# Two-layer hybrid mixer and mixture-of-experts network over 512 tokens

A Trainium2 kernel in Tile, and a series of changes to it. Each change is traced through the code, then its result is given.

`build` runs two layers, each with a `mixer` phase in the `mx` pool and a `moe` phase in the `mo` pool, on activations `xT` that keep features on partitions and tokens in the free dimension. Weights stream through rotating SBUF slots by `wblock` on the sync DMA queue, and `dense` multiplies operands split into high and low parts with three matmuls per `k`. Norm statistics come from ScalarE squares that TensorE sums into four 32-partition strips of `pst`; `rstd` transposes and adds the strips, and `rsqrt` runs on VectorE. Router logits accumulate in `prt`, `route` turns them token-major and picks two experts per token, and `experts` gathers tokens with one-hot matmuls, runs the experts in pairs and adds the combined result to `xT`. Accesses to each tile are tracked, and the waits between engines and the reuse of slots follow from that.

## The inputs

The reference program's inputs, by name, type and shape:

~~~text
x: float32 [1, 256, 1024]
c: float32 [1, 1024]
ctx: float32 [1, 256, 1024]
c_ctx: float32 [1024]
w_mod: float32 [2, 1024, 6144]
b_mod: float32 [2, 6144]
g_mix: float32 [2, 1024]
g_ffn: float32 [2, 1024]
w_in: float32 [2, 1024, 5280]
conv_w: float32 [2, 4, 512]
conv_b: float32 [2, 512]
lru_wa: float32 [2, 2, 8, 64, 64]
lru_ba: float32 [2, 2, 512]
lru_wi: float32 [2, 2, 8, 64, 64]
lru_bi: float32 [2, 2, 512]
lru_lambda: float32 [2, 2, 512]
mla_gq: float32 [2, 256]
mla_wuq: float32 [2, 256, 768]
mla_gkv: float32 [2, 128]
mla_wukv: float32 [2, 128, 1024]
gqa_gq: float32 [2, 64]
gqa_gk: float32 [2, 64]
w_branch: float32 [2, 3, 512, 1024]
w_out: float32 [2, 1024, 1024]
moe_wg: float32 [2, 1024, 4]
moe_bg: float32 [2, 4]
moe_we: float32 [2, 1024, 32]
moe_be: float32 [2, 32]
moe_w1: float32 [2, 32, 1024, 256]
moe_w3: float32 [2, 32, 1024, 256]
moe_w2: float32 [2, 32, 256, 1024]
g_final: float32 [1024]
~~~

## The kernel

This version passes the check below. Parts that the changes do not touch are left out, as marked.

~~~python
import math
import numpy as np
import concourse.bass as bass
import concourse.tile as tile
from concourse import mybir
F32 = mybir.dt.float32
F32R = mybir.dt.float32r
BF16 = mybir.dt.bfloat16
I32 = mybir.dt.int32
AF = mybir.ActivationFunctionType
ALU = mybir.AluOpType
AX = mybir.AxisListType.X
PSUM = bass.MemoryType.PSUM
D, SEQ, CTX, DEPTH = 1024, 256, 256, 2
EPS = 1e-6
CAP = 64
NE = 32
W_BLOCKS = [(0, 256), (256, 256), (512, 160), (672, 256), (928, 256), (1184, 256),
            (1440, 256), (1696, 256), (1952, 256)] + [(2208 + 256 * i, 256) for i in range(12)]
W_OFF = {}
_o = 0
for _c, _n in W_BLOCKS:
    W_OFF[_c] = (_o, _n)
    _o += 8 * _n
CI, CPM, CPG, CON, COH, CTR, CRT, CIO, CSL = 0, 128, 256, 384, 416, 448, 576, 1600, 1856
NC = 1872 + 32
SGM, SGF, SCW, SCB, SBA, SBI, SLM, SGQ, SGKV, SHQ, SHK, SBM, SBR, SWR = (
    0, 8, 16, 32, 36, 44, 52, 60, 62, 63, 64, 65, 113, 114)
NS = 114 + 8 * 36
class Net:
    def __init__(self, tc, ap, dbg=None):
        self.tc, self.nc, self.ap, self.dbg = tc, tc.nc, ap, dbg or {}
        self.fallback, self.nw, self.na = True, 3, (19, 20)
        self.wcnt = self.nx = 0
        self.nb1 = 16
    def ps(self, tag, shape=(128, 512), dt=F32, name=None):
        return self.pp.tile(list(shape), dt, tag=tag, name=name or "ps_" + tag)
    def tiny(self, shape, dt=F32, name="ty"):
        return self.ty.tile(list(shape), dt, name=name)
    def tiny1(self, shape, dt=F32, name="ty"):
        return self.ty1.tile(list(shape), dt, name=name)
    def dump(self, name, ap):
        if name in self.dbg:
            self.nc.sync.dma_start(self.dbg[name], ap)
    def mark(self, name, ins):
        if hasattr(self, "marks"):
            self.marks.append((name, ins.ins.name))
    def dumpi(self, name, i, ap):
        if name in self.dbg:
            self.nc.sync.dma_start(self.dbg[name][:, i, :], ap)
    def wblock(self, src, shape):
        n = self.wcnt % (self.nw + self.nx)
        self.wcnt += 1
        if n < self.nw:
            t = self.wp.tile([128, 2048], F32, tag="w", name="wblk")
        else:
            t = self.mo.tile([128, 2048], F32, tag="wx", name="wblk", bufs=self.nx)
        n = int(np.prod(shape))
        v = t[:, :n]
        if len(shape) == 2:
            v = v.rearrange("p (a b) -> p a b", b=shape[1])
        elif len(shape) == 3:
            v = v.rearrange("p (a b c) -> p a b c", b=shape[1], c=shape[2])
        if src is not None:
            self.nc.sync.dma_start(v, src)
        return v
    def win(self, l, c):
        off, n = W_OFF[c]
        return self.wblock(self.ap["w_in"][l, :, off:off + 8 * n].rearrange("p (k c) -> p k c", c=n), (8, n))
    def rsqrt(self, out, ms, shape):
        v = self.nc.vector
        y, t = out, self.tiny(shape, name="nt")
        v.tensor_scalar(y.bitcast(I32), ms.bitcast(I32), -0.5, 1597463007.0, op0=ALU.mult, op1=ALU.add)
        for _ in range(3):
            v.tensor_tensor(t, y, y, op=ALU.mult)
            v.scalar_tensor_tensor(t, t, -0.5, ms, op0=ALU.mult, op1=ALU.mult)
            v.scalar_tensor_tensor(y, t, 1.5, y, op0=ALU.add, op1=ALU.mult)
    def bcast_rows(self, ps, cols):
        for t, c in enumerate(cols):
            self.nc.tensor.transpose(ps[:, 128 * t:128 * t + 128], c, self.ident)
    def stat(self, p, j, off, T):
        sq = self.sqp.tile([128, 512], F32, tag="sq", name="sq")
        self.nc.scalar.activation(sq[:, :T], self.xT[:, j, off:off + T], AF.Square)
        q = j % 4
        self.nc.tensor.matmul(p[32 * q:32 * q + 32, :T], self.ones32, sq[:, :T], start=j < 4, stop=j >= 4)
    def rows(self):
        return self.sqp.tile([128, 512], F32, tag="rows", name="rows")
    def rstd(self, p, T, rows=None):
        nc, TT = self.nc, T // 128
        if rows is None:
            rows = self.rows()
            nc.vector.tensor_copy(rows[:, :T], p[:, :T])
        pc = self.ps("t", (128, 4, 128))
        for t in range(TT):
            nc.tensor.transpose(pc[:, t, :], rows[:, 128 * t:128 * t + 128], self.ident)
        ss = self.tiny([128, TT], name="ss")
        nc.vector.reduce_sum(ss, pc[:, :TT, :].rearrange("p t (c r) -> p t c r", r=32)[:, :, :, 0], axis=AX)
        ms = self.tiny([128, TT], name="ms")
        nc.vector.tensor_scalar(ms, ss, 1.0 / D, EPS, op0=ALU.mult, op1=ALU.add)
        r = self.tiny([128, TT], name="rs")
        self.rsqrt(r, ms, [128, TT])
        return r
    def rstd_b(self, r, T):
        pb = self.ps("m")
        self.bcast_rows(pb, [r[:, t:t + 1].to_broadcast([128, 128]) for t in range(T // 128)])
        return pb
    def norm(self, pb, off, T, G, SH, j, out):
        nc = self.nc
        for s in range(T // 256):
            r = 1 - s if T == 512 else 0
            c = slice(256 * s, 256 * s + 256)
            nc.vector.scalar_tensor_tensor(out[:, c], self.xT[:, j, off:off + T][:, c], G[:, j, r:r + 1], pb[:, c],
                                           op0=ALU.mult, op1=ALU.mult)
            nc.scalar.activation(out[:, c], out[:, c], AF.Identity, bias=SH[:, j, r:r + 1])
    def norm_split(self, pb, G, SH, j, hi, lo):
        nc = self.nc
        t = self.sqp.tile([128, 512], F32, tag="sq", name="hf")
        for s in range(2):
            c, sh = slice(256 * s, 256 * s + 256), SH[:, j, 1 - s:2 - s]
            nc.vector.scalar_tensor_tensor(t[:, c], self.xT[:, j, c], G[:, j, 1 - s:2 - s], pb[:, c],
                                           op0=ALU.mult, op1=ALU.mult)
            if j % 2:
                nc.scalar.activation(hi[:, c], t[:, c], AF.Identity, bias=sh)
                nc.vector.scalar_tensor_tensor(lo[:, c], t[:, c], sh, hi[:, c].bitcast(F32),
                                               op0=ALU.add, op1=ALU.subtract)
            else:
                nc.scalar.activation(t[:, c], t[:, c], AF.Identity, bias=sh)
        if j % 2 == 0:
            self.split(t, hi, lo, nc.gpsimd)
    def split(self, src, hi, lo, eng=None):
        self.nc.scalar.activation(hi, src, AF.Copy)
        if eng is None:
            self.nc.vector.tensor_tensor(lo, src, hi.bitcast(F32), op=ALU.subtract)
        else:
            self.gtt(lo, src, hi.bitcast(F32), ALU.subtract)
    def gtt(self, out, a, b, op):
        self.nc.gpsimd.tensor_tensor(out, a, b, op=op)
    def gcopy(self, out, a):
        self.nc.gpsimd.tensor_scalar(out, a, 1.0, None, op0=ALU.mult)
    def wsplit(self, w, c0, nk, m=128, eng=None):
        parts = []
        for k0 in range(0, nk, 4):
            t = self.mx.tile([128, 2, 4, 128], F32R, tag="sp", name="spl")
            hi, lo = t[:, 0, :, :m], t[:, 1, :, :m]
            self.split(w[:, k0:k0 + 4, c0:c0 + m], hi, lo, eng)
            parts += [(hi[:, k], lo[:, k]) for k in range(4)]
        return parts
    def dense(self, p, w, x, cs, first=True, last=True, mark=None):
        nk = len(x)
        for k in range(nk):
            (hi, lo), (xh, xl) = w[k], x[k]
            i = self.nc.tensor.matmul(p, hi, xh[:, cs], start=first and k == 0, stop=False)
            if k == 0 and mark:
                self.mark(mark, i)
            self.nc.tensor.matmul(p, hi, xl[:, cs], start=False, stop=False)
            self.nc.tensor.matmul(p, lo, xh[:, cs], start=False, stop=last and k == nk - 1)
    def gr(self, tag, name, dt=F32, shape=(128, 512)):
        return self.mx.tile(list(shape), dt, tag=tag, name=name)
    def gl(self, tag, name, dt=F32):
        return self.mx.tile([128, self.Tq], dt, tag="b" if tag == "a" and self.Tq == 256 else tag, name=name)
    def mod_steps(self, l, b):
        st = {}
        def step(k):
            if k == 0:
                st["p"] = self.ps("d")
            p = st["p"]
            w = self.wblock(self.ap["w_mod"][l, 128 * k:128 * k + 128, 2048 * b:2048 * b + 2048], (2048,))
            for c in range(4):
                self.nc.tensor.matmul(p[32 * c:32 * c + 32, :], self.csil[:, k, :], w[:, 512 * c:512 * c + 512],
                                      start=k == 0, stop=k == 7)
            if k == 7:
                self.mod_end(l, b, p)
        return [lambda k=k: step(k) for k in range(8)]
    def mod_first(self, l):
        nc, st = self.nc, {}
        def step(h, k2):
# ... lines 177 to 207 left out
            m = self.sqp.tile([128, 512], F32, tag="rows", name="mrow")
# ... lines 209 to 221 left out
    def mod_end(self, l, b, p):
        nc = self.nc
        m = self.sqp.tile([128, 512], F32, tag="rows", name="mrow")
# ... lines 225 to 256 left out
    def gain(self, sc, g):
        for r in range(2):
            self.nc.vector.scalar_tensor_tensor(sc[:, :, r], sc[:, :, r], 1.0, g, op0=ALU.add, op1=ALU.mult)
    def proj(self, tag, w, c0, m, cs, hT, mark=None, xs=None):
        p = self.ps(tag)
        self.dense(p[:m, cs], self.wsplit(w, c0, 8, m), hT, xs or cs, mark=mark)
        return p
    def mixer(self, l, pb):
# ... lines 265 to 270 left out
        L, A, Z = slice(lo, 512), slice(0, 512), slice(0, Tq)
# ... lines 272 to 282 left out
        def xsplit(kh, i):
            return self.wsplit(w[i // 2][:, 4 * kh:4 * kh + 4], 128 * (i % 2), 4)
# ... lines 285 to 291 left out
        def domods(n):
            for _ in range(min(n, len(mods))):
                mods.pop(0)()
        bd = []
        for i in range(4):
            t = self.mx.tile([128, 4, 128], F32, tag="z" if full else "a", name="bd")
# ... lines 298 to 319 left out
        wuq = self.mx.tile([128, 2, 768], F32, tag="wuq", name="wuq")
        nc.sync.dma_start(wuq, ap["mla_wuq"][l].rearrange("(k p) c -> p k c", p=128))
        wukv = self.mx.tile([128, 1024], F32, tag="wukv", name="wukv")
# ... lines 323 to 325 left out
        def lru(i2):
            A_, G_ = {}, {}
            T = self.gr("lt", "lt", F32, (128, 4, 512))
# ... lines 329 to 362 left out
        def sq_of(p, cs):
            q = self.sqp.tile([128, 512], F32, tag="sq", name="sqn")
            s.activation(q[:, cs], p[:, cs], AF.Square)
            return q
        def tok_major(rows, parts):
            pc = self.ps("t", (128, 4, 128))
            for t in range(4):
                n = parts(t)
                if n:
                    nc.tensor.transpose(pc[:, t, :n], rows[:n, 128 * t:128 * t + 128], self.ident[:n, :n])
            return pc
        def rope_in(x, n, perm, cs, sn, eng):
            pr = self.ps("m")
            nc.tensor.matmul(pr[:n, :256], perm[:n, :n], x[:n], start=True, stop=True)
            a = self.sqp.tile([128, 512], F32, tag="sq", name="ra")
            v.tensor_tensor(a[:n, :256], pr[:n, :256], sn[:n], op=ALU.mult)
            if eng is v:
                v.tensor_tensor(x[:n], x[:n], cs[:n], op=ALU.mult)
            else:
                self.gtt(x[:n], x[:n], cs[:n], ALU.mult)
            v.tensor_tensor(x[:n], x[:n], a[:n, :256], op=ALU.add)
# ... lines 384 to 390 left out
        rows = self.sqp.tile([128, 512], F32, tag="rows", name="rows")
# ... lines 392 to 420 left out
        def gates(i2):
            w = self.win(l, 928 + 256 * i2)
            for i in (2 * i2, 2 * i2 + 1):
                p = self.proj("acc", w, 128 * (i % 2), 128, L, hT)
                a, x = self.gl("z", "ga"), self.gl("gt", "gx")
                s.activation(x, p[:, L], AF.Copy)
                s.activation(a, p[:, L], AF.Square, scale=0.044715 ** 0.5)
                v.scalar_tensor_tensor(a, a, 1.0, x, op0=ALU.add, op1=ALU.mult)
                s.activation(a, a, AF.Tanh, scale=0.7978845608028654)
                v.scalar_tensor_tensor(a, a, 1.0, x, op0=ALU.add, op1=ALU.mult)
                gel.append(a)
# ... lines 432 to 468 left out
        def softmax(pS, n, rs):
            nb = self.tiny([128, 1], name="nb")
            v.reduce_max(nb, pS[:, :n], axis=AX, negate=True)
            v.tensor_tensor(nb, nb, rs, op=ALU.mult)
            P = self.gr("a", "P")
            sm_ = self.tiny([128, 1], name="sm")
            s.activation(P[:, :n], pS[:, :n], AF.Exp, bias=nb, scale=rs, accum_out=sm_)
            r = self.tiny([128, 1], name="r")
            v.reciprocal(r, sm_)
            v.tensor_scalar(P[:, :n], P[:, :n], r, None, op0=ALU.mult)
            return P
        def attend(qk, vcols, po, rs):
            for st in range(t0 // 2, 2):
# ... lines 482 to 491 left out
                for c2 in range(nk // 256):
                    PT = []
# ... lines 494 to 508 left out
        def y_split(ys):
            out = []
            for i in range(4):
                hi, lw = self.gl("y", "yh", F32R), self.gl("y", "yl", F32R)
                self.split(ys[:, i], hi, lw)
                out.append((hi, lw))
            return out
        steps = [(0, j) for j in range(8)]
        def fill(y, n):
            for _ in range(n):
                b, j = steps.pop(0)
                merge(b, j, y)
                domods(-(-len(mods) // (24 - 8 * b - j)))
# ... lines 522 to 528 left out
        for i in range(4):
# ... lines 530 to 536 left out
            V = self.gr("a", "V", F32, (128, 4, 128))
# ... lines 538 to 542 left out
            QT = [self.gl("a", "QT") for _ in range(2)]
            KT = KTs[i % 2]
# ... lines 545 to 568 left out
        rows = self.sqp.tile([128, 512], F32, tag="rows", name="rows")
# ... lines 570 to 593 left out
        for i in range(4):
# ... lines 595 to 599 left out
            s.activation(x, p[:, L], AF.Identity, scale=self.gqs[l][:, 2:3])
            nc.tensor.matmul(pa[32 * i:32 * i + 32, L], self.onesh, q[:, L], start=True, stop=True)
            gq.append(x)
        rows = self.sqp.tile([128, 512], F32, tag="rows", name="rows")
        v.tensor_copy(rows[:, L], pa[:, L])
        pc = tok_major(rows, lambda t: 128 if t >= t0 else 0)
        ms = self.tiny([128, 4, 8], name="qms")
        v.tensor_scalar(ms[:, t0:].rearrange("p t (c r) -> p t c r", r=2),
                        pc[:, t0:, :].rearrange("p t (c r) -> p t c r", r=32)[:, :, :, 0:2],
                        1.0 / 64, EPS, op0=ALU.mult, op1=ALU.add)
        qrs = self.tiny([128, 4, 8], name="qrs")
        self.rsqrt(qrs[:, t0:], ms[:, t0:], [128, 4 - t0, 8])
        pv_ = self.ps("t", (128, 4, 128))
        for t in range(4):
            nc.tensor.transpose(pv_[:, t, :], gvT[:, 128 * t:128 * t + 128], self.ident)
        gv = self.gr("a", "gv", F32, (128, 4, 128))
        s.activation(gv, pv_, AF.Copy)
        for i in range(4):
            rope_in(gq[i][:, Tq - 256:], 128, self.permG, self.cosG, self.sinG, g)
        steps += [(1, j) for j in range(8)]
        y2 = self.gr("lt", "y2", F32, (128, 4, Tq))
        for i in range(4):
            po = self.ps("o")
            kv = i // 2
            qk = []
            for hh in range(2):
                q = self.gl("a", "qs", F32R)
                r, o = slice(64 * hh, 64 * hh + 64), slice(64 - 64 * hh, 128 - 64 * hh)
                self.split(gq[i][r], q[r], q[o])
                qk.append([(q, kh[kv]), (q[r], kl[kv][r])])
            attend(qk, lambda c, hh: gv[:, c, 64 * kv:64 * kv + 64], po, lambda t, hh: qrs[:, t, 2 * i + hh:2 * i + hh + 1])
            v.tensor_copy(y2[:, i], po[:, L])
# ... lines 632 to 634 left out
        fill(y2, 8)
        domods(99)
        T2 = 512 if l == 0 else 256
        x2 = 512 - T2
        pst, prt = self.ps("m"), self.ps("o")
        def tail(j):
            self.stat(pst, j, x2, T2)
            for r in range(T2 // 256):
                nc.tensor.matmul(prt[:36, 256 * r:256 * r + 256], self.wrg[l][:, 1 - r if T2 == 512 else 0, j, :],
                                 self.xT[:, j, x2 + 256 * r:x2 + 256 * r + 256], start=j + r == 0, stop=j == 7,
                                 skip_group_check=True)
        for j in range(8):
            if j % 2 == 0:
                w = self.wblock(ap["w_out"][l, :, 2048 * (j // 2):2048 * (j // 2) + 2048]
                                .rearrange("p (k c) -> p k c", c=256), (8, 256))
            p = self.proj("acc", w, 128 * (j % 2), 128, L, zs, f"wo{j}", Z)
            self.residual(j, p, lo, Tq, lo, M[:, 16:24, :])
            if j:
                tail(j - 1)
        tail(7)
        return pst, prt
    def residual(self, j, p, plo, T, xlo, G):
        for s in range(T // 256):
            x = self.xT[:, j, xlo + 256 * s:xlo + 256 * s + 256]
            r = 1 if xlo + 256 * s < 256 else 0
            self.nc.vector.scalar_tensor_tensor(x, p[:, plo + 256 * s:plo + 256 * s + 256], G[:, j, r:r + 1], x,
                                                op0=ALU.mult, op1=ALU.add)
    def route(self, l, p, rs, T):
        nc = self.nc
        v, s, g = nc.vector, nc.scalar, nc.gpsimd
        TT = T // 128
        lt = self.sqp.tile([128, 512], F32, tag="rows", name="lgT")
        s.activation(lt[:36, :T], p[:36, :T], AF.Copy)
        pt = self.ps("t", (128, 4, 128))
        for t in range(TT):
            nc.tensor.transpose(pt[:, t, :36], lt[:36, 128 * t:128 * t + 128], self.ident[:36, :36])
        Lg = self.tiny1([128, TT, 36], name="Lg")
        for t in range(TT):
            r = (1 if t < 2 else 0) if T == 512 else 0
            v.scalar_tensor_tensor(Lg[:, t, :], pt[:, t, :36], rs[:, t:t + 1], self.rrow[l][:, r, :],
                                   op0=ALU.mult, op1=ALU.add)
        gl, el = Lg[:, :, 0:4], Lg[:, :, 4:36]
        def b(x, n):
            return x[:, :, None].to_broadcast([128, TT, n])
        def io(n):
            return self.iota[:, None, :n].to_broadcast([128, TT, n])
        def first(eq, n, nm):
            cand = self.tiny1([128, TT, n], name=nm + "c")
            v.scalar_tensor_tensor(cand, eq, -64.0, io(n), op0=ALU.mult, op1=ALU.add)
            i = self.tiny1([128, TT], name=nm + "i")
            v.tensor_reduce(i, cand, axis=AX, op=ALU.min)
            oh = self.tiny1([128, TT, n], name=nm + "o")
            v.tensor_tensor(oh, cand, b(i, n), op=ALU.is_equal)
            return i, oh
# ... lines 689 to 702 left out
        v.tensor_tensor(tmp, el.rearrange("p t (g e) -> p t g e", e=8), goh[:, :, :, None].to_broadcast([128, TT, 4, 8]),
                        op=ALU.mult)
        es = self.tiny1([128, TT, 8], name="es")
        v.reduce_sum(es, tmp.rearrange("p t g e -> p t e g"), axis=AX)
        m1 = self.tiny1([128, TT], name="m1")
        v.reduce_max(m1, es, axis=AX)
        d1 = self.tiny1([128, TT, 8], name="d1")
        v.tensor_tensor(d1, es, b(m1, 8), op=ALU.subtract)
        eq1 = self.tiny1([128, TT, 8], name="eq1")
        v.tensor_scalar(eq1, d1, 0.0, None, op0=ALU.is_ge)
# ... lines 713 to 719 left out
        kp = self.mo.tile([128, 4, TT], F32, tag="kp", name="kp")
# ... lines 721 to 727 left out
        ek = self.mo.tile([128, 2, TT], F32, tag="ek", name="ek")
        for k, i in enumerate((i1, i2)):
            v.scalar_tensor_tensor(ek[:, k, :], gi, 8.0, i, op0=ALU.mult, op1=ALU.add)
        v.tensor_scalar(ek, ek, 576.0, None, op0=ALU.add)
# ... lines 732 to 742 left out
        rk = self.mo.tile([128, 2, TT], F32, tag="rk", name="rk")
# ... lines 744 to 749 left out
        mci = self.mo.tile([128, 1], I32, tag="mci", name="mci")
        v.tensor_scalar(mci, mc, -0.498, None, op0=ALU.add)
        return kp, ek, rk, mci
    def keys(self, kp, ek, rk, T):
        nc, TT = self.nc, T // 128
        v = nc.vector
        a = self.tiny([128, 2, TT], name="ka")
        v.tensor_scalar(a, rk, 0.0, -1e6, op0=ALU.is_lt, op1=ALU.mult)
# ... lines 758 to 762 left out
        kr = self.mo.tile([128, 4, T], F32, tag="krow", name="krow")
        for i in range(4):
            p = self.ps("t")
            self.bcast_rows(p, [kp[:, i, t:t + 1].to_broadcast([128, 128]) for t in range(TT)])
            nc.scalar.activation(kr[:, i, :T], p[:, :T], AF.Copy)
        return kr
    def experts(self, l, T, xlo, hh, kp, krow):
        nc = self.nc
        v, s, g = nc.vector, nc.scalar, nc.gpsimd
        TT = T // 128
        GF = self.modT[l][:, 40:48, :]
        ap = self.ap
        XG, W, H, CB, OB = {}, {}, {}, {}, {}
        def load(P):
            def blk(n, e, k):
                return self.wblock(ap[n][l, e].rearrange("(p k) f -> p k f", k=k), (k, 2048 // k))
            es = (2 * P, 2 * P + 1)
            W[P] = [[blk(n, e, k) for e in es] for n, k in (("moe_w1", 8), ("moe_w3", 8), ("moe_w2", 2))]
        def gather(q):
            kq = self.tiny([128, 2, TT], name="kq")
            v.tensor_scalar(kq, kp[:, 0:2, :], float(-256 * q), None, op0=ALU.add)
            G = self.mo.tile([128, TT, 256], F32R, tag="G", name="G", bufs=1)
            for t in range(TT):
                v.tensor_scalar(G[:, t, :], self.iota, kq[:, 0, t:t + 1], None, op0=ALU.is_equal)
                v.scalar_tensor_tensor(G[:, t, :], self.iota, kq[:, 1, t:t + 1], G[:, t, :].bitcast(F32),
                                       op0=ALU.is_equal, op1=ALU.add)
            xg = self.mo.tile([128, 8, 256], F32, tag="xg", name="xg", bufs=2)
            for j2 in range(4):
                p = self.ps("acc", (128, 2, 256))
                for jj in range(2):
                    j = 2 * j2 + jj
                    n = 0
                    for part in range(2):
                        for t in range(TT):
                            nc.tensor.matmul(p[:, jj, :], hh[part][:, t, j, :], G[:, t, :],
                                             start=n == 0, stop=n == 2 * TT - 1)
                            n += 1
                s.activation(xg[:, 2 * j2:2 * j2 + 2, :], p, AF.Copy)
            XG[q] = xg
        def combiner(P):
            sid = self.sid[:, P:P + 1]
            Cp = self.mo.tile([128, T], F32R, tag="C", name="C", bufs=4)
            v.tensor_scalar(Cp[:, :T], krow[:, 0, :T], sid, None, op0=ALU.is_equal)
            v.scalar_tensor_tensor(Cp[:, :T], krow[:, 1, :T], sid, Cp[:, :T].bitcast(F32),
                                   op0=ALU.is_equal, op1=ALU.add)
            pw = self.tiny([128, 2], name="pw")
            for k in range(2):
                junk = self.sqp.tile([128, 512], F32, tag="sq", name="junk")
                v.scalar_tensor_tensor(junk[:, :T], krow[:, k, :T], sid, krow[:, 2 + k, :T],
                                       op0=ALU.is_equal, op1=ALU.mult, accum_out=pw[:, k:k + 1])
            pw1 = self.tiny([128, 1], name="pw1")
            v.tensor_scalar(pw1, pw[:, 0:1], pw[:, 1:2], 0.5, op0=ALU.add, op1=ALU.mult)
            CB[P] = Cp, pw1
        def up(P):
            combiner(P)
            xg, ws = XG[P // 2], W[P]
            ph = self.ps("s", (128, 2, 256))
            for w3 in range(2):
                for k in range(8):
                    for i in range(2):
                        c0 = 128 * (P % 2) + 64 * i
                        ii = nc.tensor.matmul(ph[64 * i:64 * i + 64, w3, :], xg[:, k, c0:c0 + 64],
                                              ws[w3][i][:, k, :], start=k == 0, stop=k == 7)
                        if k + i + w3 == 0:
                            self.mark(f"P{P}", ii)
            th = self.mo.tile([128, 256], F32, tag="th", name="th", bufs=2)
            s.activation(th, ph[:, 0, :], AF.Tanh, scale=0.5)
            v.scalar_tensor_tensor(th, th, 1.0, ph[:, 0, :], op0=ALU.add, op1=ALU.mult)
            he = self.mo.tile([128, 256], F32, tag="he", name="he", bufs=2)
            v.scalar_tensor_tensor(he, th, CB[P][1], ph[:, 1, :], op0=ALU.mult, op1=ALU.mult)
            H[P] = he
        def down(P):
            he, ws = H.pop(P), W.pop(P)
            pt = self.ps("t", (128, 2, 128))
            hv = he.rearrange("p (f k) -> p k f", k=2)
            for k in range(2):
                nc.tensor.transpose(pt[:, k, :], hv[:, k, :], self.ident)
            hT = self.mo.tile([128, 2, 128], F32, tag="heT", name="heT", bufs=2)
            v.tensor_copy(hT, pt)
            ob = [self.mo.tile([128, 1024], F32R, tag="ob", name="ob", bufs=6) for _ in range(2)]
            for half in range(2):
                po = self.ps("o" if half == 0 else "m")
                for k in range(2):
                    for i in range(2):
                        nc.tensor.matmul(po[64 * i:64 * i + 64, :], hT[:, k, 64 * i:64 * i + 64],
                                         ws[2][i][:, k, 512 * half:512 * half + 512], start=k == 0, stop=k == 1)
                cs = slice(512 * half, 512 * half + 512)
                self.split(po, ob[0][:, cs], ob[1][:, cs])
            OB[P] = ob
        def combine(Ps, tail=None):
            o, c = [OB.pop(P) for P in Ps], [CB.pop(P) for P in Ps]
            m = 2 * len(Ps)
            for j in range(8):
                p = self.ps("acc")
                for n in range(m):
                    nc.tensor.matmul(p[:, :T], o[n // 2][n % 2][:, 128 * j:128 * j + 128], c[n // 2][0][:, :T],
                                     start=n == 0, stop=n == m - 1)
                self.residual(j, p, 0, T, xlo, GF)
                if tail:
                    tail(j)
# ... lines 863 to 884 left out
    def moe_end(self, l):
# ... lines 886 to 891 left out
        def tail(j):
            for t in range(2):
                nc.tensor.transpose(ps[t][j // 4][:, 128 * (j % 4):128 * (j % 4) + 128],
                                    self.xT[:, j, 256 + 128 * t:384 + 128 * t], self.ident)
        def end():
            ss = self.tiny([128, 2, 2], name="fss")
            for t in range(2):
                for h in range(2):
                    sq = self.sqp.tile([128, 512], F32, tag="sq", name="fsq")
# ... lines 901 to 906 left out
            for t in range(2):
                ot = self.mo.tile([128, 1024], F32, tag="ob", name="ot", bufs=6)
# ... lines 909 to 914 left out
    def moe(self, l, pst, prt):
        nc, tc = self.nc, self.tc
        v, s = nc.vector, nc.scalar
        T = 512 if l == 0 else 256
        xlo = 512 - T
        TT = T // 128
        M = self.modT[l]
        if l == DEPTH - 1:
            self.grow = self.mo.tile([128, D], F32, tag="grow", name="grow")
# ... lines 924 to 930 left out
        hh = [self.mo.tile([128, TT, 8, 128], F32R, tag=f"hh{i}", name=f"hh{i}") for i in range(2)]
        for j4 in range(2):
            hb = [self.mo.tile([128, 2, 512], F32, tag="ob", name="hT2", bufs=6) for _ in range(2)]
# ... lines 934 to 936 left out
            for t in range(TT):
# ... lines 938 to 943 left out
                f = self.sqp.tile([128, 8, 64], F32, tag="sq", name="hraw")
# ... lines 945 to 957 left out
    def build(self):
# ... lines 959 to 962 left out
        with es:
            cp = es.enter_context(tc.tile_pool(name="cp", bufs=1))
            self.ty = es.enter_context(tc.tile_pool(name="ty", bufs=2))
            self.ty1 = es.enter_context(tc.tile_pool(name="ty1", bufs=1))
            sqp = es.enter_context(tc.tile_pool(name="sqp", bufs=1)).tile
            self.sqp = type("SQ", (), {"tile": staticmethod(
                lambda sh, dt, tag, name: sqp(sh, dt, tag=tag, name=name, bufs={"sq": 3, "rows": 1}[tag]))})
            self.wp = es.enter_context(tc.tile_pool(name="wp", bufs=self.nw))
            self.pp = es.enter_context(tc.tile_pool(name="pp", bufs=1, space=PSUM))
# ... lines 972 to 974 left out
            cin = cp.tile([128, 16], F32, name="cin")
            nc.scalar.dma_start(cin, ap["cvec"])
            self.cp = cp
            self.cst = cst = cp.tile([128, NC], F32, name="cst")
            nc.scalar.dma_start(cst[:, :CTR], ap["consts"][:, :CTR])
            self.small = [cp.tile([128, NS], F32, name=f"small{l}") for l in range(DEPTH)]
            nc.scalar.dma_start(self.small[0], ap["small"][0])
            self.ident = cst[:, CI:CI + 128]
            self.permM = cst[:, CPM:CPM + 128]
            self.permG = cst[:, CPG:CPG + 128]
            self.ones32 = cst[:, CON:CON + 32]
            self.onesh = cst[:, COH:COH + 32]
            self.cosM, self.sinM, self.cosG, self.sinG = [cst[:, CRT + 256 * i:CRT + 256 * i + 256] for i in range(4)]
            self.iota = cst[:, CIO:CIO + 256]
            self.sid = cst[:, CSL:CSL + 16]
            th = cp.tile([128, 16], F32, name="cth")
            s.activation(th, cin[:, 0:16], AF.Tanh, scale=0.5)
            v.scalar_tensor_tensor(th, th, 1.0, cin[:, 0:16], op0=ALU.add, op1=ALU.mult)
            self.csil = cp.tile([128, 8, 32], F32, name="csil")
# ... lines 994 to 996 left out
            self.modT = [cp.tile([128, 48, 2], F32, name=f"modT{l}") for l in range(DEPTH)]
            self.wrg = [cp.tile([128, 2 - l, 8, 36], F32, name=f"wrg{l}") for l in range(DEPTH)]
            self.rrow = [cp.tile([128, 2, 36], F32, name=f"rrow{l}") for l in range(DEPTH)]
            self.xT = cp.tile([128, 8, 512], F32, name="xT")
            for l in range(DEPTH):
                with tc.tile_pool(name="mx", bufs=1) as mx:
                    mt = mx.tile
                    nbm = {"h": 16, "y": 8, "z": 8, "a": self.na[l], "b": self.nb1, "lt": 1, "gt": 2, "sp": 3,
                           "wuq": 1, "wukv": 1}
                    self.mx = type("MX", (), {"tile": staticmethod(
                        lambda sh, dt, tag, name, bufs=None: mt(sh, dt, tag=tag, name=name, bufs=nbm[tag]))})
                    if l == 0:
                        pb = self.load_x()
                    else:
                        pb = self.rstd_b(self.rstd(None, 512, self.nrow), 512)
                    pst, prt = self.mixer(l, pb)
                self.dump(f"xm{l}", self.xT)
                with tc.tile_pool(name="mo", bufs=1) as mo:
                    self.mo = mo
                    self.wcnt, self.nx = 0, (4, 7)[l]
                    self.moe(l, pst, prt)
                self.wcnt = self.nx = 0
                self.dump(f"xe{l}", self.xT)
    def load_x(self):
        nc, ap = self.nc, self.ap
        src = [ap["ctx"][0, 0:128], ap["ctx"][0, 128:256], ap["x"][0, 0:128], ap["x"][0, 128:256]]
        pst = self.ps("m")
        xs = []
        for h in range(2):
            for t in range(4):
                x = self.gr("y", "xs")
                nc.sync.dma_start(x, src[t][:, 512 * h:512 * h + 512])
                xs.append(x)
        for j in range(8):
            p = self.ps("acc", (128, 4, 128))
            for t in range(4):
                nc.tensor.transpose(p[:, t, :], xs[4 * (j // 4) + t][:, 128 * (j % 4):128 * (j % 4) + 128], self.ident)
            (nc.vector.tensor_copy if j % 2 else nc.scalar.copy)(self.xT[:, j, :].rearrange("p (t q) -> p t q", q=128), p)
        for j in range(8):
            self.stat(pst, j, 0, 512)
        return self.rstd_b(self.rstd(pst, 512), 512)
    def late_consts(self):
        nc, ap, cp, cst = self.nc, self.ap, self.cp, self.cst
        v = nc.vector
        nc.sync.dma_start(cst[:, CTR:], ap["consts"][:, CTR:])
        nc.sync.dma_start(self.small[1], ap["small"][1])
        self.tri = cp.tile([128, 128], BF16, name="tri")
        v.tensor_copy(self.tri, cst[:, CTR:CTR + 128])
        self.onesb = cp.tile([128, 128], BF16, name="onesb")
        v.memset(self.onesb, 1.0)
        self.lru_sp, self.lru_sn, self.hba, self.hbi, self.gqs = [], [], [], [], []
        for l in range(DEPTH):
            self.prep_cols(cp, l)
    def prep_cols(self, cp, l):
        nc = self.nc
        v, s = nc.vector, nc.scalar
        sm = self.small[l]
        lam = sm[:, SLM:SLM + 8]
        a = cp.tile([128, 8], F32, name=f"la{l}")
        v.tensor_scalar(a, lam, -1.0, None, op0=ALU.mult)
        v.tensor_tensor(a, a, lam, op=ALU.min)
        e = cp.tile([128, 8], F32, name=f"le{l}")
        s.activation(e, a, AF.Exp)
        d = cp.tile([128, 8], F32, name=f"ld{l}")
# ... lines 1061 to 1064 left out
        acc = cp.tile([128, 8], F32, name=f"lc{l}")
# ... lines 1066 to 1071 left out
        m = cp.tile([128, 8], F32, name=f"lm{l}")
        v.tensor_scalar(m, lam, -1.0, 0.0, op0=ALU.mult, op1=ALU.max)
        v.scalar_tensor_tensor(acc, acc, 2.0, m, op0=ALU.mult, op1=ALU.add)
        sp = cp.tile([128, 8], F32, name=f"lsp{l}")
        v.tensor_scalar(sp, acc, 2.0, None, op0=ALU.mult)
        self.lru_sp.append(sp)
        sn = cp.tile([128, 8], F32, name=f"lsn{l}")
        v.tensor_scalar(sn, acc, -4.0, None, op0=ALU.mult)
        self.lru_sn.append(sn)
        hb = cp.tile([128, 16], F32, name=f"hb{l}")
        v.tensor_scalar(hb, sm[:, SBA:SBA + 16], 0.5, None, op0=ALU.mult)
        self.hba.append(hb[:, 0:8])
        self.hbi.append(hb[:, 8:16])
        gq = cp.tile([128, 3], F32, name=f"gqs{l}")
        v.tensor_scalar(gq[:, 0:2], sm[:, SGQ:SGQ + 2], 96 ** -0.5, None, op0=ALU.mult)
        v.tensor_scalar(gq[:, 2:3], sm[:, SHQ:SHQ + 1], 0.125, None, op0=ALU.mult)
        self.gqs.append(gq)
def _rope(n, rot):
    f32 = np.float32
    rows = n // 64
    row = np.repeat(np.arange(rows), 64).astype(f32)
    col = np.tile(np.arange(64), rows).astype(f32)
    q = rot // 4
    fr = (f32(10000.0) ** (-np.arange(q, dtype=f32) / f32(q))).astype(f32)
    ang = np.concatenate([row[:, None] * fr, col[:, None] * fr], -1)
    return np.cos(ang).astype(f32), np.sin(ang).astype(f32)
# ... lines 1098 to 1119 left out
def _cols(a):
    a = np.asarray(a)
    return a.reshape(-1, 128).T
def prepare(I):
    I = {k: np.asarray(a) for k, a in I.items()}
    ins = {"consts": _consts()}
    small = np.zeros((DEPTH, 128, NS), np.float32)
    w_in = np.empty((DEPTH, 128, 8 * 5280), np.float32)
    bd = np.zeros((DEPTH, 128, 2, 2, 4, 128), np.float32)
    for l in range(DEPTH):
        sm = small[l]
        sm[:, SGM:SGM + 8] = _cols(I["g_mix"][l])
# ... lines 1132 to 1145 left out
        sm[4:36, SBR] = I["moe_be"][l]
        wr = sm[:, SWR:SWR + 288].reshape(128, 8, 36)
        wr[:, :, :4] = I["moe_wg"][l].reshape(8, 128, 4).transpose(1, 0, 2)
        wr[:, :, 4:] = I["moe_we"][l].reshape(8, 128, 32).transpose(1, 0, 2)
        sm[:, SWR:SWR + 288] = wr.reshape(128, 288)
        wi = I["w_in"][l].reshape(8, 128, -1)
        for c, (off, n) in W_OFF.items():
            w_in[l, :, off:off + 8 * n] = wi[:, :, c:c + n].transpose(1, 0, 2).reshape(128, 8 * n)
        for gi, nm in enumerate(("lru_wa", "lru_wi")):
            for d in range(2):
                for b in range(8):
                    h = b % 2
                    bd[l, 64 * h:64 * h + 64, gi, d, b // 2, 64 * h:64 * h + 64] = I[nm][l, d, b]
    ins["small"] = small
    ins["w_in"] = w_in
    ins["lru_bd"] = bd.reshape(DEPTH, 128, 2048)
    ins["w_out"] = np.ascontiguousarray(
        I["w_out"].reshape(DEPTH, 8, 128, 4, 256).transpose(0, 2, 3, 1, 4)).reshape(DEPTH, 128, 8192)
    ins["cvec"] = np.ascontiguousarray(np.concatenate(
        [_cols(I["c"][0]), _cols(I["c_ctx"])], 1))
    ins["gfin"] = I["g_final"].reshape(1, D)
    q = I["mla_wuq"].reshape(DEPTH, 256, 8, 96)
    ins["mla_wuq"] = np.concatenate([q[..., :64].reshape(DEPTH, 256, 512), q[..., 64:].reshape(DEPTH, 256, 256)], -1)
    q = I["mla_wukv"].reshape(DEPTH, 128, 8, 128)
    ins["mla_wukv"] = np.concatenate([q[..., :64].reshape(DEPTH, 128, 512), q[..., 64:].reshape(DEPTH, 128, 512)], -1)
    for k in ("x", "ctx", "w_mod", "w_branch", "moe_w1", "moe_w3", "moe_w2"):
        ins[k] = np.ascontiguousarray(I[k])
    return ins
def kernel(**inputs):
    import concourse.bacc as _bacc
    from concourse.bass_utils import run_bass_kernel_spmd as _run
    ins = prepare(inputs)
    nc = _bacc.Bacc("TRN2", target_bir_lowering=False, num_devices=1)
    ap = {k: nc.dram_tensor(k, a.shape, mybir.dt.from_np(a.dtype), kind="ExternalInput").ap() for k, a in ins.items()}
    ap["out"] = nc.dram_tensor("out_0_dram", (1, SEQ, D), F32, kind="ExternalOutput").ap()
    with tile.TileContext(nc) as tc:
        net = Net(tc, ap)
        net.build()
    r = _run(nc, [ins], core_ids=[0])
    return r.results[0]["out_0_dram"]
~~~

## The check

Each version is built for the chip and then run in the instruction-level simulator with its race detector on. The run must end, and the outputs must be finite and agree with the reference within bounds. A version can fail by a data race (a PSUM bank conflict among them), a semaphore race, a deadlock, NaN or inf, wrong values, a read of memory that it has not written, or a refusal by the build. The simulator fills memory that was never written with NaN and refuses most reads of bytes that still belong to an earlier tile. Tile gives a tile its slot at its first write; tiles of one tag take their slots in the order in which the code first writes them, while other ready work may be reordered; a deadlock over slots is found when the kernel is built.

## Change 1, to the kernel above

~~~diff
--- before.py
+++ after.py
@@ -83,20 +83,33 @@
         self.nc.scalar.activation(sq[:, :T], self.xT[:, j, off:off + T], AF.Square)
         q = j % 4
         self.nc.tensor.matmul(p[32 * q:32 * q + 32, :T], self.ones32, sq[:, :T], start=j < 4, stop=j >= 4)
+    def stat_add(self, p, j, off, T):
+        nc = self.nc
+        sq = self.rows() if j == 0 else self.sqp.tile([128, 512], F32, tag="sq", name="sq")
+        nc.scalar.activation(sq[:, :T], self.xT[:, j, off:off + T], AF.Square)
+        if j == 0:
+            self.ssum = sq
+        elif j < 7:
+            self.gtt(self.ssum[:, :T], self.ssum[:, :T], sq[:, :T], ALU.add)
+        else:
+            for t in range(T // 128):
+                for i, q in enumerate((self.ssum, sq)):
+                    nc.tensor.matmul(p[:, t:t + 1], q[:, 128 * t:128 * t + 128], self.ones32[:, :1],
+                                     start=i == 0, stop=i == 1)
     def rows(self):
         return self.sqp.tile([128, 512], F32, tag="rows", name="rows")
-    def rstd(self, p, T, rows=None):
+    def row_sums(self, rows, T):
         nc, TT = self.nc, T // 128
-        if rows is None:
-            rows = self.rows()
-            nc.vector.tensor_copy(rows[:, :T], p[:, :T])
         pc = self.ps("t", (128, 4, 128))
         for t in range(TT):
             nc.tensor.transpose(pc[:, t, :], rows[:, 128 * t:128 * t + 128], self.ident)
         ss = self.tiny([128, TT], name="ss")
         nc.vector.reduce_sum(ss, pc[:, :TT, :].rearrange("p t (c r) -> p t c r", r=32)[:, :, :, 0], axis=AX)
+        return ss
+    def rstd(self, ss, T):
+        TT = T // 128
         ms = self.tiny([128, TT], name="ms")
-        nc.vector.tensor_scalar(ms, ss, 1.0 / D, EPS, op0=ALU.mult, op1=ALU.add)
+        self.nc.vector.tensor_scalar(ms, ss[:, :TT], 1.0 / D, EPS, op0=ALU.mult, op1=ALU.add)
         r = self.tiny([128, TT], name="rs")
         self.rsqrt(r, ms, [128, TT])
         return r
@@ -638,11 +651,15 @@
         x2 = 512 - T2
         pst, prt = self.ps("m"), self.ps("o")
         def tail(j):
-            self.stat(pst, j, x2, T2)
+            self.stat_add(pst, j, x2, T2)
+            if j % 2 == 0:
+                return
             for r in range(T2 // 256):
-                nc.tensor.matmul(prt[:36, 256 * r:256 * r + 256], self.wrg[l][:, 1 - r if T2 == 512 else 0, j, :],
-                                 self.xT[:, j, x2 + 256 * r:x2 + 256 * r + 256], start=j + r == 0, stop=j == 7,
-                                 skip_group_check=True)
+                for i in range(2):
+                    nc.tensor.matmul(prt[64 * i:64 * i + 36, 256 * r:256 * r + 256],
+                                     self.wrg[l][:, 1 - r if T2 == 512 else 0, j - 1 + i, :],
+                                     self.xT[:, j - 1 + i, x2 + 256 * r:x2 + 256 * r + 256], start=j + r == 1,
+                                     stop=j == 7, skip_group_check=True)
         for j in range(8):
             if j % 2 == 0:
                 w = self.wblock(ap["w_out"][l, :, 2048 * (j // 2):2048 * (j // 2) + 2048]
@@ -664,10 +681,13 @@
         v, s, g = nc.vector, nc.scalar, nc.gpsimd
         TT = T // 128
         lt = self.sqp.tile([128, 512], F32, tag="rows", name="lgT")
-        s.activation(lt[:36, :T], p[:36, :T], AF.Copy)
+        for i in range(2):
+            s.activation(lt[64 * i:64 * i + 36, :T], p[64 * i:64 * i + 36, :T], AF.Copy)
         pt = self.ps("t", (128, 4, 128))
         for t in range(TT):
-            nc.tensor.transpose(pt[:, t, :36], lt[:36, 128 * t:128 * t + 128], self.ident[:36, :36])
+            for i in range(2):
+                nc.tensor.matmul(pt[:, t, :36], lt[64 * i:64 * i + 36, 128 * t:128 * t + 128],
+                                 self.ident[64 * i:64 * i + 36, 64 * i:64 * i + 36], start=i == 0, stop=i == 1)
         Lg = self.tiny1([128, TT, 36], name="Lg")
         for t in range(TT):
             r = (1 if t < 2 else 0) if T == 512 else 0
@@ -1008,7 +1028,7 @@
                     if l == 0:
                         pb = self.load_x()
                     else:
-                        pb = self.rstd_b(self.rstd(None, 512, self.nrow), 512)
+                        pb = self.rstd_b(self.rstd(self.row_sums(self.nrow, 512), 512), 512)
                     pst, prt = self.mixer(l, pb)
                 self.dump(f"xm{l}", self.xT)
                 with tc.tile_pool(name="mo", bufs=1) as mo:
@@ -1034,7 +1054,9 @@
             (nc.vector.tensor_copy if j % 2 else nc.scalar.copy)(self.xT[:, j, :].rearrange("p (t q) -> p t q", q=128), p)
         for j in range(8):
             self.stat(pst, j, 0, 512)
-        return self.rstd_b(self.rstd(pst, 512), 512)
+        rows = self.rows()
+        nc.vector.tensor_copy(rows, pst)
+        return self.rstd_b(self.rstd(self.row_sums(rows, 512), 512), 512)
     def late_consts(self):
         nc, ap, cp, cst = self.nc, self.ap, self.cp, self.cst
         v = nc.vector
~~~

The change sums squares with `stat_add`, splits `rstd` into `row_sums` and `rstd`, and accumulates router logits in two partition halves of `prt`, which `route` folds with two accumulating matmuls per token tile. Two things are to be checked: whether the matmuls from partitions 0 and 64 may both write `pt[:, t, :36]` in one bank, and whether `start=j + r == 1` opens every region of `prt` correctly.

For each token tile `route` issues two matmuls into `pt[:, t, :36]`, with stationary operands `lt[64 * i:64 * i + 36, ...]`. One contracts partitions 0 to 35 and the other 64 to 99, so they use different row groups of the PE array. Each stationary slice has 128 columns, so both outputs cover all four quadrants of the 2 KiB bank of `pt`. The ScalarE copies order `lt` against its readers, but no line makes the second matmul wait for the first. The Trainium skill, page "PSUM — Partial Sum Buffer", says that different row tiles cannot access one bank at the same time and that software must keep them apart. With 36 columns each, the pair races.

In `tail` the first pass beyond the return is `j` = 1, so `start=j + r == 1` holds at `r` = 0 for both `i`. Each start clears the whole bank's bits in its own quadrants, so `r` = 1 overwrites correctly. `prt` is sound; the race in `pt` decides.

Verdict: it fails with a data race.

Result: the version failed with a data race.

~~~text
PsumBankConflict: PSUM bank conflict (core 0): PE WRITE(ps_t_4650) and the earlier PE WRITE(ps_t_4650) both use PSUM bank 3, partitions 0-31, and nothing orders them: the earlier instruction is PE instruction #2228 and engine PE is only synchronized with PE instructions through #2223. PSUM collision: two Tensor Engine matmuls from different row tiles (stationary operands at SBUF partitions 0 and 64, tiling mode 64x128) write the same PSUM bank quadrant (partitions 0-127 and 0-127) without ordering. The PE array runs different row tiles of one tiling mode concurrently; on trn2 this is NRT error 1004 (PSUM_COLLISION) at 4 or more fp32 columns per matmul and silently wrong sums at 1-2 columns. Order the two with a semaphore wait, or put them on different banks. (neuron-cc's scheduler fences such pairs, in a pass concourse does not run; Tile serializes the accesses to each PSUM bank.)
[cut]
~~~

## Change 2, to the kernel above

~~~diff
--- before.py
+++ after.py
@@ -83,20 +83,33 @@
         self.nc.scalar.activation(sq[:, :T], self.xT[:, j, off:off + T], AF.Square)
         q = j % 4
         self.nc.tensor.matmul(p[32 * q:32 * q + 32, :T], self.ones32, sq[:, :T], start=j < 4, stop=j >= 4)
+    def stat_add(self, p, j, off, T):
+        nc = self.nc
+        sq = self.rows() if j == 0 else self.sqp.tile([128, 512], F32, tag="sq", name="sq")
+        nc.scalar.activation(sq[:, :T], self.xT[:, j, off:off + T], AF.Square)
+        if j == 0:
+            self.ssum = sq
+        elif j < 7:
+            self.gtt(self.ssum[:, :T], self.ssum[:, :T], sq[:, :T], ALU.add)
+        else:
+            for t in range(T // 128):
+                for i, q in enumerate((self.ssum, sq)):
+                    nc.tensor.matmul(p[:, t:t + 1], q[:, 128 * t:128 * t + 128], self.ones32[:, :1],
+                                     start=i == 0, stop=i == 1)
     def rows(self):
         return self.sqp.tile([128, 512], F32, tag="rows", name="rows")
-    def rstd(self, p, T, rows=None):
+    def row_sums(self, rows, T):
         nc, TT = self.nc, T // 128
-        if rows is None:
-            rows = self.rows()
-            nc.vector.tensor_copy(rows[:, :T], p[:, :T])
         pc = self.ps("t", (128, 4, 128))
         for t in range(TT):
             nc.tensor.transpose(pc[:, t, :], rows[:, 128 * t:128 * t + 128], self.ident)
         ss = self.tiny([128, TT], name="ss")
         nc.vector.reduce_sum(ss, pc[:, :TT, :].rearrange("p t (c r) -> p t c r", r=32)[:, :, :, 0], axis=AX)
+        return ss
+    def rstd(self, ss, T):
+        TT = T // 128
         ms = self.tiny([128, TT], name="ms")
-        nc.vector.tensor_scalar(ms, ss, 1.0 / D, EPS, op0=ALU.mult, op1=ALU.add)
+        self.nc.vector.tensor_scalar(ms, ss[:, :TT], 1.0 / D, EPS, op0=ALU.mult, op1=ALU.add)
         r = self.tiny([128, TT], name="rs")
         self.rsqrt(r, ms, [128, TT])
         return r
@@ -638,11 +651,15 @@
         x2 = 512 - T2
         pst, prt = self.ps("m"), self.ps("o")
         def tail(j):
-            self.stat(pst, j, x2, T2)
+            self.stat_add(pst, j, x2, T2)
+            if j % 2 == 0:
+                return
             for r in range(T2 // 256):
-                nc.tensor.matmul(prt[:36, 256 * r:256 * r + 256], self.wrg[l][:, 1 - r if T2 == 512 else 0, j, :],
-                                 self.xT[:, j, x2 + 256 * r:x2 + 256 * r + 256], start=j + r == 0, stop=j == 7,
-                                 skip_group_check=True)
+                for i in range(2):
+                    nc.tensor.matmul(prt[64 * i:64 * i + 36, 256 * r:256 * r + 256],
+                                     self.wrg[l][:, 1 - r if T2 == 512 else 0, j - 1 + i, :],
+                                     self.xT[:, j - 1 + i, x2 + 256 * r:x2 + 256 * r + 256], start=j + r == 1,
+                                     stop=j == 7, skip_group_check=True)
         for j in range(8):
             if j % 2 == 0:
                 w = self.wblock(ap["w_out"][l, :, 2048 * (j // 2):2048 * (j // 2) + 2048]
@@ -664,10 +681,12 @@
         v, s, g = nc.vector, nc.scalar, nc.gpsimd
         TT = T // 128
         lt = self.sqp.tile([128, 512], F32, tag="rows", name="lgT")
-        s.activation(lt[:36, :T], p[:36, :T], AF.Copy)
+        self.nc.gpsimd.memset(lt[:100, :T], 0.0)
+        for i in range(2):
+            s.activation(lt[64 * i:64 * i + 36, :T], p[64 * i:64 * i + 36, :T], AF.Copy)
         pt = self.ps("t", (128, 4, 128))
         for t in range(TT):
-            nc.tensor.transpose(pt[:, t, :36], lt[:36, 128 * t:128 * t + 128], self.ident[:36, :36])
+            nc.tensor.matmul(pt[:, t, :36], lt[:100, 128 * t:128 * t + 128], self.fold[:100], start=True, stop=True)
         Lg = self.tiny1([128, TT, 36], name="Lg")
         for t in range(TT):
             r = (1 if t < 2 else 0) if T == 512 else 0
@@ -1008,7 +1027,7 @@
                     if l == 0:
                         pb = self.load_x()
                     else:
-                        pb = self.rstd_b(self.rstd(None, 512, self.nrow), 512)
+                        pb = self.rstd_b(self.rstd(self.row_sums(self.nrow, 512), 512), 512)
                     pst, prt = self.mixer(l, pb)
                 self.dump(f"xm{l}", self.xT)
                 with tc.tile_pool(name="mo", bufs=1) as mo:
@@ -1034,7 +1053,9 @@
             (nc.vector.tensor_copy if j % 2 else nc.scalar.copy)(self.xT[:, j, :].rearrange("p (t q) -> p t q", q=128), p)
         for j in range(8):
             self.stat(pst, j, 0, 512)
-        return self.rstd_b(self.rstd(pst, 512), 512)
+        rows = self.rows()
+        nc.vector.tensor_copy(rows, pst)
+        return self.rstd_b(self.rstd(self.row_sums(rows, 512), 512), 512)
     def late_consts(self):
         nc, ap, cp, cst = self.nc, self.ap, self.cp, self.cst
         v = nc.vector
@@ -1042,6 +1063,8 @@
         nc.sync.dma_start(self.small[1], ap["small"][1])
         self.tri = cp.tile([128, 128], BF16, name="tri")
         v.tensor_copy(self.tri, cst[:, CTR:CTR + 128])
+        self.fold = cp.tile([128, 36], F32, name="fold")
+        v.tensor_tensor(self.fold, self.ident[:, :36], self.ident[:, 64:100], op=ALU.add)
         self.onesb = cp.tile([128, 128], BF16, name="onesb")
         v.memset(self.onesb, 1.0)
         self.lru_sp, self.lru_sn, self.hba, self.hbi, self.gqs = [], [], [], [], []
~~~

The change sums squares with `stat_add`, splits `rstd`, and accumulates router logits in two halves of `prt`, which `route` folds with one matmul of `lt[:100]` against a new constant `fold`. Two things are to be checked: whether all of `lt[:100, :T]` holds finite, correctly ordered data when that matmul reads it, and whether `pst` holds per-token sums in the layout that the new `rstd` reads.

`self.nc.gpsimd.memset(lt[:100, :T], 0.0)` is the first write of `lt` and covers partitions 0 to 99. The two activations overwrite 0 to 35 and 64 to 99; they touch the same bytes, so the tracked dependence puts them after the memset, and the matmul after all three. Partitions 36 to 63 stay 0.0. In `fold`, rows `m` and `64 + m` have a 1 in column `m`, so one matmul adds both halves of the logits for each token.

In `stat_add`, `ssum` holds the squares of `j` = 0, GpSimd adds `j` = 1 to 6, and at `j` = 7 two matmuls per token tile contract `ssum` and the last `sq` over 128 partitions against one column of `ones32`. The stationary slice is 128 tokens, so `p[:, t:t + 1]` has tokens on partitions and sums all 1024 features. `rstd` reads exactly these columns as `ss[:, :TT]`. A start for the next `t` clears written-bits, not data, so finished columns keep their sums.

Verdict: it passes the check.

Result: the version passed the check.

## Change 3, on top of change 2

~~~diff
--- before.py
+++ after.py
@@ -681,7 +681,6 @@
         v, s, g = nc.vector, nc.scalar, nc.gpsimd
         TT = T // 128
         lt = self.sqp.tile([128, 512], F32, tag="rows", name="lgT")
-        self.nc.gpsimd.memset(lt[:100, :T], 0.0)
         for i in range(2):
             s.activation(lt[64 * i:64 * i + 36, :T], p[64 * i:64 * i + 36, :T], AF.Copy)
         pt = self.ps("t", (128, 4, 128))
~~~

The change removes the `gpsimd` memset of `lt[:100, :T]` in `route`, leaving the two activations as the only writers of `lt` before the matmul with `fold`. Two things are to be checked: whether every partition of `lt[:100]` that the matmul reads has been written in this tile, and whether the zero rows of `fold` keep partitions 36 to 63 out of the result.

After the change `lt` is written only by `s.activation(lt[64 * i:64 * i + 36, :T], p[64 * i:64 * i + 36, :T], AF.Copy)`, which covers partitions 0 to 35 and 64 to 99. The matmul takes `lt[:100, 128 * t:128 * t + 128]` as its stationary operand, so it also reads partitions 36 to 63, and these 28 have no writer in this tile. Tag `rows` has one buffer, so `lt` takes over the slot that held `self.ssum`, the tile that `stat_add` got from `self.rows()`. The bytes in partitions 36 to 63 still belong to that earlier tile, and the read at `t` = 0 is refused.

The ones of `ident[:, :36]` lie in rows 0 to 35 and those of `ident[:, 64:100]` in rows 64 to 99, so rows 36 to 63 of `fold` are zero. They act only in the product, after the operand has been read. On a chip they would cancel the finite sums of squares left there, so only the simulator's rule is broken.

Verdict: it reads memory that it has not written, or goes out of bounds.

Result: the version read memory that it had not written, or went out of bounds.

~~~text
RuntimeError: Attempt to read data for sbuf tensor lgT_4649 (id: 789) accessed memory that's potentially conflicting with
  - rows_4381 (line 987, 
~~~

## Change 4, on top of change 2

~~~diff
--- before.py
+++ after.py
@@ -1053,9 +1053,7 @@
             (nc.vector.tensor_copy if j % 2 else nc.scalar.copy)(self.xT[:, j, :].rearrange("p (t q) -> p t q", q=128), p)
         for j in range(8):
             self.stat(pst, j, 0, 512)
-        rows = self.rows()
-        nc.vector.tensor_copy(rows, pst)
-        return self.rstd_b(self.rstd(self.row_sums(rows, 512), 512), 512)
+        return self.rstd_b(self.rstd(pst, 512), 512)
     def late_consts(self):
         nc, ap, cp, cst = self.nc, self.ap, self.cp, self.cst
         v = nc.vector
~~~

The change makes `load_x` pass `pst` straight to `rstd`, dropping the copy into `rows` and the call of `row_sums`. Two things are to be checked: whether `pst[:, :4]`, as `stat` fills it, holds one sum per token with tokens on partitions as `rstd` expects, and whether the partial sums in the four 32-partition strips of `pst` are added together before `rstd` uses them.

`stat` uses `self.ones32`, 32 columns, as the stationary operand and `sq[:, :T]` as the moving one, and writes `p[32 * q:32 * q + 32, :T]`. In `pst` the 512 tokens therefore run along the free dimension, and the 32 partitions of a strip repeat one sum. `rstd` reads `ss[:, :TT]` with `TT` = 4, which is `pst[:, :4]`, tokens 0 to 3 only. `rstd_b` spreads entry `[p, t]` to token `128 * t + p`, so all 512 tokens get factors taken from four of them.

Strip `q` accumulates `j` = `q` and `j` = `q + 4`, that is 256 of the 1024 features. The strips were added by `reduce_sum` in `row_sums`, which `load_x` no longer calls, while `rstd` still scales by `1.0 / D`. Each mean square thus covers a quarter of the features. Every byte read has been written and ordered, so the run ends, but the first norm of layer 0 feeds the mixer wrong factors and the output is wrong.

Verdict: it gives wrong values.

Result: the version gave wrong values.

~~~text
output 0 (1, 256, 1024): relative error 9.192e-01 (under 2e-2 is asked for); farthest at (0, 212, 386): -12.60095500946045 for 10.445859909057617
~~~

## Change 5, on top of change 2

~~~diff
--- before.py
+++ after.py
@@ -686,7 +686,9 @@
             s.activation(lt[64 * i:64 * i + 36, :T], p[64 * i:64 * i + 36, :T], AF.Copy)
         pt = self.ps("t", (128, 4, 128))
         for t in range(TT):
-            nc.tensor.matmul(pt[:, t, :36], lt[:100, 128 * t:128 * t + 128], self.fold[:100], start=True, stop=True)
+            for i in range(2):
+                nc.tensor.matmul(pt[:, t, :36], lt[64 * i:64 * i + 36, 128 * t:128 * t + 128],
+                                 self.ident[64 * i:64 * i + 36, 64 * i:64 * i + 36], start=i == 0, stop=i == 1)
         Lg = self.tiny1([128, TT, 36], name="Lg")
         for t in range(TT):
             r = (1 if t < 2 else 0) if T == 512 else 0
~~~

The change replaces the single matmul with `fold` in `route` by two accumulating matmuls per token tile, which read `lt` and `ident` at partitions 0 to 35 and 64 to 99. Two things are to be checked: whether `start=i == 0` leaves every `pt[:, t, :36]` with the sum of both halves, and whether matmuls from those two row positions may write the same bank of `pt` back to back.

With `i` = 0 the start clears the written-bits of the bank of `pt` and stores the logits from the lower half of `lt`; with `i` = 1 the bits of these 36 columns are set and those from the upper half are added. The start for the next `t` clears bits, not data. Taken strictly one after the other, every `pt[:, t, :36]` would hold both halves, and the rows of `lt` that are read are all written.

The operands `lt[0:36]` and `lt[64:100]` occupy row groups 0 to 1 and 2 to 3 of the PE array. The Trainium skill, page "TensorE: Matmul & The Clock Gate", says that matmuls in distinct row groups run concurrently. Each stationary slice has 128 columns, so both outputs span partitions 0 to 127, and `pt`, 4 × 128 fp32, is one 2 KiB bank. Both therefore write the same bank and quadrants with no wait between them. PSUM does not arbitrate such writes, so the overwrite and the add race, and a chip would collide too.

Verdict: it fails with a data race.

Result: the version failed with a data race.

~~~text
PsumBankConflict: PSUM bank conflict (core 0): PE WRITE(ps_t_4653) and the earlier PE WRITE(ps_t_4653) both use PSUM bank 3, partitions 0-31, and nothing orders them: the earlier instruction is PE instruction #2232 and engine PE is only synchronized with PE instructions through #2223. PSUM collision: two Tensor Engine matmuls from different row tiles (stationary operands at SBUF partitions 0 and 64, tiling mode 64x128) write the same PSUM bank quadrant (partitions 0-127 and 0-127) without ordering. The PE array runs different row tiles of one tiling mode concurrently; on trn2 this is NRT error 1004 (PSUM_COLLISION) at 4 or more fp32 columns per matmul and silently wrong sums at 1-2 columns. Order the two with a semaphore wait, or put them on different banks. (neuron-cc's scheduler fences such pairs, in a pass concourse does not run; Tile serializes the accesses to each PSUM bank.)
[cut]
~~~

## Change 6, on top of change 2

~~~diff
--- before.py
+++ after.py
@@ -651,15 +651,11 @@
         x2 = 512 - T2
         pst, prt = self.ps("m"), self.ps("o")
         def tail(j):
-            self.stat_add(pst, j, x2, T2)
-            if j % 2 == 0:
-                return
+            self.stat(pst, j, x2, T2)
             for r in range(T2 // 256):
-                for i in range(2):
-                    nc.tensor.matmul(prt[64 * i:64 * i + 36, 256 * r:256 * r + 256],
-                                     self.wrg[l][:, 1 - r if T2 == 512 else 0, j - 1 + i, :],
-                                     self.xT[:, j - 1 + i, x2 + 256 * r:x2 + 256 * r + 256], start=j + r == 1,
-                                     stop=j == 7, skip_group_check=True)
+                nc.tensor.matmul(prt[:36, 256 * r:256 * r + 256], self.wrg[l][:, 1 - r if T2 == 512 else 0, j, :],
+                                 self.xT[:, j, x2 + 256 * r:x2 + 256 * r + 256], start=j + r == 0, stop=j == 7,
+                                 skip_group_check=True)
         for j in range(8):
             if j % 2 == 0:
                 w = self.wblock(ap["w_out"][l, :, 2048 * (j // 2):2048 * (j // 2) + 2048]
~~~

The change returns `tail` in `mixer` to `stat` and to one router matmul per `j` and `r` into `prt[:36]`, leaving `route` and `rstd` as they were. Two things are to be checked: whether `prt[64:100]` holds written logits when `route` copies it into `lt`, and whether `pst` as filled by `stat` has the per-token layout that `rstd` reads from `ss[:, :TT]`.

`tail` now writes only `prt[:36, 256 * r:256 * r + 256]`. The stationary slice of `wrg` has 36 columns, so partitions 0 to 35 are the only ones of `prt` that any matmul names. `route` still runs its copy for `i` = 1, which reads `p[64:100, :T]`. Tag `o` has one buffer, and earlier tiles such as `po = self.ps("o")` of the attention loop used the same bank. Partitions 64 to 99 still belong to such a tile, so the ScalarE read is refused. A chip would be harmed as well, because `fold` adds row `64 + m` to logit `m`.

`stat` puts tokens along the free dimension of `pst` and one partial sum per 32-partition strip. `rstd` reads `ss[:, :TT]` as one full sum per token on partitions, so the factors would be wrong: a second fault. All 128 partitions of those columns are written, however, so that read is allowed and would show only when outputs are compared. The refused read of `prt` ends the run before that.

Verdict: it reads memory that it has not written, or goes out of bounds.

Result: the version read memory that it had not written, or went out of bounds.

~~~text
RuntimeError: Attempt to read data for psum tensor ps_o_4312 (id: 259) accessed memory that's potentially conflicting with
  - ps_o_3481 (line 989, 
~~~
